# A change to a kernel

A Trainium2 kernel in Tile. Each change is traced through the code before it is run; then its result is given, and at the end why.

## The inputs

From the reference program:

~~~python
D_MODEL = 2048
BATCH = 1
SEQ = 256
DEPTH = 1
D_FF = 5632
EPS = 1e-6
SSM_WIDTH = 1024
SSM_GROUP = 16
SSM_GROUPS = SSM_WIDTH // SSM_GROUP
SSM_STATE = 64
DT_MIN = 1e-3
DT_MAX = 1e-1
N_HEADS = 16
N_KV = 4
HEADS_PER_KV = N_HEADS // N_KV
HEAD_DIM = 64
CMP_LEN = 32
CMP_STRIDE = 16
CMP_HID = 256
SEL_BLOCK = 64
N_SEL = 16
WINDOW = 512
Q_BLOCK = 128
SEL_FORCE = 1e4
NEG_INF = -1e30
N_BUCKETS = 32
MAX_DIST = 1024
Q_COLS = N_HEADS * HEAD_DIM
KV_COLS = N_KV * HEAD_DIM
NSA_GATE_COLS = 3 * N_HEADS
IN_COLS = SSM_WIDTH + Q_COLS + 6 * KV_COLS + NSA_GATE_COLS + 2 * D_MODEL
kernel_name = "hybrid_s5_nsa_macaron_block"
~~~

The reference program's inputs, by name, type and shape:

~~~text
x: float32 [1, 256, 2048]
ffn1_pre_g: float32 [1, 2048]
ffn1_w_gate: float32 [1, 2048, 5632]
ffn1_w_up: float32 [1, 2048, 5632]
ffn1_w_down: float32 [1, 5632, 2048]
ffn1_post_g: float32 [1, 2048]
mix_pre_g: float32 [1, 2048]
w_in: float32 [1, 2048, 7728]
ssm_a_re: float32 [1, 64, 64]
ssm_a_im: float32 [1, 64, 64]
ssm_log_dt: float32 [1, 64]
ssm_b_re: float32 [1, 64, 64, 16]
ssm_b_im: float32 [1, 64, 64, 16]
ssm_c_re: float32 [1, 64, 16, 64]
ssm_c_im: float32 [1, 64, 16, 64]
ssm_d: float32 [1, 1024]
ssm_glu_w1: float32 [1, 1024, 2048]
ssm_glu_w2: float32 [1, 1024, 2048]
cmp_pos: float32 [1, 32, 64]
cmp_k_w1: float32 [1, 2048, 256]
cmp_k_w2: float32 [1, 256, 64]
cmp_v_w1: float32 [1, 2048, 256]
cmp_v_w2: float32 [1, 256, 64]
nsa_w_o: float32 [1, 1024, 2048]
w_out: float32 [1, 2048, 2048]
mix_post_g: float32 [1, 2048]
ffn2_pre_g: float32 [1, 2048]
ffn2_w_gate: float32 [1, 2048, 5632]
ffn2_w_up: float32 [1, 2048, 5632]
ffn2_w_down: float32 [1, 5632, 2048]
ffn2_post_g: float32 [1, 2048]
rel_bias: float32 [32, 16]
~~~

## The kernel

This version passes the check below. Parts that the changes do not touch are left out, as marked.

~~~python
import math
from contextlib import ExitStack, nullcontext
import numpy as np
import concourse.bass as bass
import concourse.tile as tile
from concourse import bacc, mybir
from concourse.bass_utils import run_bass_kernel_spmd
F32 = mybir.dt.float32
F32R = mybir.dt.float32r
I32 = mybir.dt.int32
AF = mybir.ActivationFunctionType
ALU = mybir.AluOpType
AX = mybir.AxisListType
PSUM = bass.MemoryType.PSUM
DRAM = bass.MemoryType.DRAM
D = 2048
DFF = 5632
NT = 2
KD = D // 128
NBD = D // 512
KF = DFF // 128
NBF = DFF // 512
NQ = 8
EPS = 1e-6
NEG = -1e30
FAST_BLOCKS = {"ffn1": range(5, 10), "ffn2": range(1, 10)}
FAST_PAIRS = (1, 3, 5)
DOWN_FAST = (8, 9, 10, 11, 12, 13)
DOWN_MAIN = [0, 1, 2, 3, 8, 4, 9, 5, 6, 10, 7, 11, 14, 15, 12, 16, 13, 17]
DOWN_ORDER = (DOWN_MAIN + [18, 19, 20, 21], DOWN_MAIN)
DOWN_KEPT = (18, 19, 20, 21)
RAW_BUFS = 5
SPLIT_BUFS = 4
AHEAD = 3
WORK_BUFS = 13
ACC_BUFS = 4
LAG = 3
GATE_ORDER = (1, 2, 3, 0)
EARLY_GATES = 3
OPENING = [(0, 0), 1, 2, (0, 1), (1, 0), 3, (0, 2), (1, 1), 4, (0, 3), (1, 2), (1, 3)]
ORDER = {5: 1, 6: 2, 7: 3}
MAGIC = 12582912.0
# ... lines 43 to 47 left out
GELU_C = math.sqrt(2.0 / math.pi)
BUCKET_STARTS = list(range(16)) + [16, 21, 27, 35, 46, 59, 77, 99, 128, 166, 216, 256]
class Stream:
    def __init__(self, tc, pool, items):
        self.nc = tc.nc
        self.tc = tc
        self.rest = None
        self.pool = pool
        self.items = items
        self.loads = [i for i, x in enumerate(items) if x[0] is not None]
        self.sums_pool = None
        self.raw = {}
        self.parts = {}
        self.alloc = {}
        self.rounded = []
        self.pos = 0
        self.loaded = 0
        self.freed = 0
        self.split = 0
    def load(self, n):
        while self.loaded < min(self.freed + RAW_BUFS, len(self.loads)) and self.loads[self.loaded] < n:
            i = self.loads[self.loaded]
            ap, k, c = self.items[i][:3]
            t = self.pool.tile([128, 1024], F32, name="raw", tag="raw", bufs=RAW_BUFS)
            self.nc.sync.dma_start(t[:, : k * c], ap)
            self.raw[i] = t[:, : k * c].rearrange("p (k c) -> p k c", k=k)
            self.loaded += 1
    def _parts(self, r, hl):
        nc = self.nc
        k, c = r.shape[1:]
        h, l = (x[:, : k * c].rearrange("p (k c) -> p k c", k=k) for x in hl)
        with self.behind(self.rounded[-1] if self.rounded else None):
            self.rounded.append(nc.scalar.activation(h, r, AF.Copy).ins)
        with self.behind(self.rest):
            self.rest = nc.vector.tensor_tensor(l, r, h.bitcast(F32), op=ALU.subtract).ins
        return h, l
    def behind(self, ins):
        return nullcontext() if ins is None else self.tc.issue_after(ins)
    def _pair(self):
        return [self.pool.tile([128, 1024], F32R, name=n, tag=n, bufs=SPLIT_BUFS) for n in ("hi", "lo")]
    def _split(self):
        V = self.nc.vector
        i = self.split
        _, k, c, group, kind = self.items[i]
        if kind is None:
            if group is None:
                hl = self._pair()
            elif group in self.alloc:
                t = self.alloc[group]()
                hl = [t[:, :1024], t[:, 1024:]]
            else:
                return False
            self.parts[i] = self._parts(self.raw.pop(i), hl)
            self.freed += 1
        elif kind == 0:
            if self.sums_pool is None:
                return False
            x, y = self.raw[i], self.raw[i + 1]
            self.sums = self.sums_pool.tile([128, 4, 512], F32, name="sums", tag="sums", bufs=1)
            V.tensor_tensor(self.sums[:, 0:2], x, y[:, 1:2].to_broadcast([128, 2, 512]), op=ALU.add)
            self.parts[i] = self._parts(x, self._pair())
        elif kind == 1:
            x, y = self.raw.pop(i - 1), self.raw.pop(i)
            t = self.sums
            V.tensor_tensor(t[:, 2], t[:, 0], x[:, 1], op=ALU.add)
            V.tensor_tensor(t[:, 3], t[:, 2], y[:, 0], op=ALU.add)
            hl = [self.sums_pool.tile([128, 512], F32R, name=n, tag=n, bufs=2) for n in ("hi1", "lo1")]
            self.parts[i] = self._parts(y[:, 0:1], hl)
            self.freed += 2
        else:
            self.parts[i] = self._parts(self.sums[:, 2 * kind - 4:2 * kind - 2], self._pair())
        self.split += 1
        return True
    def next(self):
        i = self.pos
        self.pos += 1
        while self.split < min(i + AHEAD + 1, len(self.items)):
            self.load(i + RAW_BUFS + AHEAD + 1)
            if not self._split():
                break
        self.load(i + RAW_BUFS + AHEAD + 1)
        return self.parts.pop(i)
class Spaces:
    def __init__(self, single, sums):
        self.single, self.sums = single, sums
        self.n = 0
    def tile(self, shape, dtype, name, tag, bufs):
        if name == "sums":
            return self.sums
        self.n += 1
        return self.single[:, (self.n - 1) % 2]
def body(tc, a):
    nc = tc.nc
    V, S, G, T = nc.vector, nc.scalar, nc.gpsimd, nc.tensor
    es = ExitStack()
    cp = es.enter_context(tc.tile_pool(name="const", bufs=1))
    st = es.enter_context(tc.tile_pool(name="stage", bufs=4))
    ap_ = es.enter_context(tc.tile_pool(name="act", bufs=1))
    wk = es.enter_context(tc.tile_pool(name="work", bufs=WORK_BUFS))
    dp = es.enter_context(tc.tile_pool(name="scratch", bufs=1, space=DRAM))
    ps = es.enter_context(tc.tile_pool(name="acc", bufs=ACC_BUFS, space=PSUM))
    xp = es.enter_context(tc.tile_pool(name="xp", bufs=8 - ACC_BUFS, space=PSUM))
    def work(dt=F32):
        return wk.tile([128, 512], dt, name="wk", tag="wk")
    ident = cp.tile([128, 128], F32, name="ident")
    G.memset(ident, 1.0)
    G.affine_select(out=ident, in_=ident, compare_op=ALU.is_equal, fill=0.0, base=0,
                    pattern=[[-1, 128]], channel_multiplier=1)
    mhalf = cp.tile([128, 1], F32, name="mhalf")
    V.memset(mhalf, -0.5)
    S.activation(cp.tile([128, 1], F32, name="ready"), mhalf, AF.Copy)
    items = []
    def queue(ap, first=None, last=None, held=0):
        n = ap.shape[0]
        for i in range(n):
            group = first if first and SPLIT_BUFS <= i < 8 else last if i >= n - held else None
            items.append((ap[i], 2, ap.shape[2] // 2, group, None))
    def queue_fast(ap, first, blocks):
        n = 0
        for nb in range(NBF):
            for q in range(16):
                fast = nb in blocks and q // 2 in FAST_PAIRS
                group = first if SPLIT_BUFS <= n < 8 else None
                items.append((ap[n], 2, 512, group, q % 2 if fast else None))
                n += 1
                if fast and q % 2:
                    items.extend((None, 2, 512, None, kind) for kind in (2, 3))
    def queue_out(ap, order, kept, fast, last):
        n = 0
        for half in range(2):
            for q in order[half]:
                for c in range(2):
                    items.append((ap[n], 2, 512, None, c if q in fast else None))
                    n += 1
                if q in fast:
                    items.extend((None, 2, 512, None, kind) for kind in (2, 3))
        for _ in range(2 * len(kept)):
            items.append((ap[n], 2, 512, last, None))
            n += 1
# ... lines 187 to 193 left out
    queue(a["w_o"])
    queue(a["w_out"], last="l2", held=8)
    queue_fast(a["ffn2_gu"], "f3", FAST_BLOCKS["ffn2"])
    queue_out(a["ffn2_d"], DOWN_ORDER, DOWN_KEPT, DOWN_FAST, "l3")
    stream = Stream(tc, st, items)
    xs = {}
    def load_x(t, c):
        xs[t, c] = work()
        nc.sync.dma_start(xs[t, c], a["x"][t * 128:(t + 1) * 128, c * 512:(c + 1) * 512])
    gains = cp.tile([128, 3, KD], F32, name="gains")
    nc.scalar.dma_start(gains, a["gains"])
# ... lines 205 to 210 left out
    def pump(n=1):
        for _ in range(n):
            if background:
                background.pop(0)()
    def block(lhs, nk, width=512, tick=None, held=0, between=None, behind=None, lag=0):
        acc = [ps.tile([128, 512], F32, name="acc", tag="acc") for _ in range(NT)]
        def products(parts, kk, t):
            wh, wl = parts
            for k in range(wh.shape[1]):
                lh, ll = lhs(t, kk + k)
                o = acc[t][:, :width]
                T.matmul(o, lh, wh[:, k, :], start=kk + k == 0, stop=False)
                T.matmul(o, lh, wl[:, k, :], start=False, stop=False)
                last_product[0] = T.matmul(o, ll, wh[:, k, :], start=False, stop=kk + k == nk - 1).ins
        kk = 0
        kept = []
        late = []
        while kk < nk:
            parts = stream.next()
            products(parts, kk, 0)
            if kk < nk - held:
                late.append((parts, kk))
                if len(late) > lag:
                    products(*late.pop(0), 1)
            else:
                kept.append((parts, kk))
                if late:
                    products(*late.pop(0), 1)
            kk += parts[0].shape[1]
            if tick is not None:
                tick(kk)
        for x in late:
            products(*x, 1)
        if held:
            if between is not None:
                between(acc)
            for n, (parts, k0) in enumerate(kept):
                ins = behind(n) if behind is not None else None
                with tc.issue_after(ins) if ins is not None else nullcontext():
                    products(parts, k0, 1)
        return acc
    def keep(name):
        pool = tc.tile_pool(name=name, bufs=1, reuse_waits="tile")
        pl = pool.__enter__()
        stream.alloc[name] = lambda: pl.tile([128, 2048], F32R, name="kept", tag="kept", bufs=8)
        return pool
    spare = [xp]
    def transpose4(src, cols=128, n=4):
        pool = spare[0]
        p = pool.tile([128, n, 128], F32, name="xp", tag=pool.name)
        for k in range(n):
            last_transpose[0] = T.transpose(p[:, k, :], src[:, k * cols:(k + 1) * cols], ident).ins
        return p
    last_transpose = [None]
    last_product = [None]
    act_h = [None] * NT
    act_l = [None] * NT
    def new_act(t):
        act_h[t] = ap_.tile([128, KD, 128], F32R, name=f"ah{t}", tag=f"ah{t}")
        act_l[t] = ap_.tile([128, KD, 128], F32R, name=f"al{t}", tag=f"al{t}")
    def act(t, kk):
        return act_h[t][:, kk, :], act_l[t][:, kk, :]
    def to_act(nat, t, c, gain):
        p = transpose4(nat)
        if gain is None:
            s = slice(4 * c, 4 * c + 4)
            S.activation(act_h[t][:, s, :], p, AF.Copy, scale=0.25)
            V.scalar_tensor_tensor(act_l[t][:, s, :], p, 0.25, act_h[t][:, s, :].bitcast(F32),
                                   op0=ALU.mult, op1=ALU.subtract)
            return
        for k in range(4):
            kk = 4 * c + k
            g = gains[:, gain, kk:kk + 1]
            S.activation(act_h[t][:, kk, :], p[:, k, :], AF.Copy, scale=g)
            V.scalar_tensor_tensor(act_l[t][:, kk, :], p[:, k, :], g, act_h[t][:, kk, :].bitcast(F32),
                                   op0=ALU.mult, op1=ALU.subtract)
    def square_sum(src, dst):
        j = work()
        S.activation(j, src, AF.Square, accum_out=dst)
    def rms_factor(sums, nm):
        s1 = cp.tile([128, 1], F32, name=nm + "s", tag=nm + "s")
        r = cp.tile([128, 1], F32, name=nm, tag=nm)
        V.tensor_reduce(s1, sums, axis=AX.X, op=ALU.add)
        V.tensor_scalar(s1, s1, 1.0 / D, EPS, op0=ALU.mult, op1=ALU.add)
        G.tensor_tensor(r, s1, mhalf, op=ALU.pow)
        return r
    def stats(nm):
        return [cp.tile([128, 4], F32, name=f"{nm}{t}", tag=f"{nm}{t}") for t in range(NT)]
    class Post:
        def __init__(self, gain_ap, half, resid, dst, nxt, nm):
            self.g, self.half, self.resid, self.dst, self.nxt, self.nm = gain_ap, half, resid, dst, nxt, nm
            self.ss = stats("po" + nm)
            self.tmp = [[None] * 4 for _ in range(NT)]
            self.res = [[None] * 4 for _ in range(NT)]
            self.r = [None] * NT
            self.part = [None] * NT
            self.rn = [None] * NT
            self.moved = [[] for _ in range(NT)]
            self.gb = {}
            self.ssn = stats("pr" + nm) if nxt is not None else None
        def gain(self, nb, pool=None):
            self.gb[nb] = pool.tile([128, 512], F32, name="gb", tag="gb", bufs=2) if pool else work()
            nc.sync.dma_start(self.gb[nb], self.g[0:1, nb * 512:(nb + 1) * 512].partition_broadcast(128))
        def take(self, x, nb, t, pool=None):
            j = pool.tile([128, 512], F32, name="junk", tag="junk", bufs=1) if pool else work()
            S.activation(j, x, AF.Square, accum_out=self.ss[t][:, nb:nb + 1])
            self.tmp[t][nb] = x if pool else work()
            f = 4.0 if self.half else 1.0
            behind = nullcontext()
            if nb == NBD - 2:
                self.part[t] = cp.tile([128, 1], F32, name=f"rs{self.nm}{t}", tag=f"rs{self.nm}{t}")
                V.tensor_reduce(self.part[t], self.ss[t][:, :nb + 1], axis=AX.X, op=ALU.add)
                V.tensor_scalar(self.part[t], self.part[t], f / D, f * EPS, op0=ALU.mult, op1=ALU.add)
            if nb == NBD - 1:
                self.r[t] = cp.tile([128, 1], F32, name=f"rp{self.nm}{t}", tag=f"rp{self.nm}{t}")
                behind = tc.issue_after(V.scalar_tensor_tensor(
                    self.r[t], self.ss[t][:, nb:nb + 1], f / D, self.part[t], op0=ALU.mult, op1=ALU.add).ins)
                G.tensor_tensor(self.r[t], self.r[t], mhalf, op=ALU.pow)
            with behind:
                V.tensor_tensor(self.tmp[t][nb], x, self.gb[nb], op=ALU.mult)
        def load_resid(self, t):
            for c in range(4):
                self.res[t][c] = work()
                nc.sync.dma_start(self.res[t][c], self.resid[t * 128:(t + 1) * 128, c * 512:(c + 1) * 512])
        def steps(self, t):
            if self.nxt is not None:
                new_act(t)
            for c in range(4):
                res = self.res[t][c]
                rs = slice(t * 128, (t + 1) * 128)
                cs = slice(c * 512, (c + 1) * 512)
                h = self.tmp[t][c]
                V.scalar_tensor_tensor(h, h, self.r[t], res, op0=ALU.mult, op1=ALU.add)
                nc.sync.dma_start(self.dst[rs, cs], h)
                if self.nxt is not None:
                    to_act(h, t, c, self.nxt)
                    self.moved[t].append(last_transpose[0])
                yield
            if self.nxt is not None:
                for c in range(4):
                    square_sum(self.tmp[t][c], self.ssn[t][:, c:c + 1])
                self.rn[t] = rms_factor(self.ssn[t], f"rn{self.nm}{t}")
    def run(gen):
        for _ in gen:
            pass
    def project_plain(lhs, nk, post, held, tick=None):
        for nb in range(NBD):
            post.gain(nb)
            if nb < NBD - 1:
                acc = block(lhs, nk, tick=tick)
                post.take(acc[0], nb, 0)
                post.take(acc[1], nb, 1)
            else:
                post.load_resid(0)
                def between(acc):
                    post.take(acc[0], nb, 0)
                    run(post.steps(0))
                    post.load_resid(1)
                def behind(n):
                    c = ORDER.get(n)
                    return post.moved[0][c] if c is not None and post.moved[0] else None
                acc = block(lhs, nk, tick=tick, held=held, between=between, behind=behind)
                post.take(acc[1], nb, 1)
        return post.steps(1)
    def first_block(name, gen):
        pool = keep(name)
        def tick(kk):
            next(gen, None)
        acc = block(act, KD, held=KD, tick=tick, between=lambda acc: run(gen))
        pool.__exit__(None, None, None)
        return acc
    def fast_left(sources, place):
        for i0, n, part in sources:
            def whole(t, j):
                w = work()[:, :n * 128].rearrange("p (n c) -> p n c", n=n)
                x, y = part(t, j)
                V.tensor_tensor(w, x.bitcast(F32), y.bitcast(F32), op=ALU.add)
                return w
# ... lines 389 to 392 left out
            V.tensor_tensor(a12, a12, a11, op=ALU.add)
            for j, x in enumerate((a22, a11, a21, a12)):
                h, l = place(j, i0, n)
                S.activation(h, x, AF.Copy)
                V.tensor_tensor(l, x, h.bitcast(F32), op=ALU.subtract)
    def fast_left_act(pool):
        step = 2 * (FAST_PAIRS[1] - FAST_PAIRS[0])
        def part(t, j):
            ks = slice(2 * FAST_PAIRS[0] + j, 2 * FAST_PAIRS[-1] + j + 1, step)
            return act_h[t][:, ks], act_l[t][:, ks]
        n = len(FAST_PAIRS)
        h, l = (pool.tile([128, 4, n, 128], F32R, name=nm) for nm in ("sh", "sl"))
        fast_left([(0, n, part)], lambda j, i, n: (h[:, j, i:i + n], l[:, j, i:i + n]))
        return lambda j, i: (h[:, j, i], l[:, j, i])
    class Both:
        def __init__(self, own, other, lhs, left, fast):
            self.other, self.lhs, self.left, self.fast = other, lhs, left, fast
            self.o = [[self.bank(own) for _ in range(2)] for _ in range(NT)]
            self.f = None
            self.started = set()
        def bank(self, pool):
            return pool.tile([128, 512], F32, name="bank", tag=pool.name)
        def product(self, key, out, lhs, w, j, last):
            (lh, ll), (wh, wl) = lhs, w
            T.matmul(out, lh, wh[:, j, :], start=key not in self.started, stop=False)
            T.matmul(out, lh, wl[:, j, :], start=False, stop=False)
            last_product[0] = T.matmul(out, ll, wh[:, j, :], start=False, stop=last).ins
            self.started.add(key)
        def half(self, parts, q, t, c, last):
            for j in range(2):
                self.product((t, c), self.o[t][c], self.lhs(t, 2 * q + j), parts, j, last and j == 1)
        def pairs(self, order, after, open_end=False):
            n_fast = sum(q in self.fast for q in order)
            for n, q in enumerate(order):
                if q in self.fast:
                    n_fast -= 1
                    self.fast_pair(q, n_fast == 0)
                else:
                    for c in range(2):
                        parts = stream.next()
                        for t in range(NT):
                            self.half(parts, q, t, c, q == order[-1] and not open_end)
                if n + 1 in after:
                    after[n + 1]()
        def fast_pair(self, q, end):
            if self.f is None:
                self.f = {i: self.bank(self.other) for i in (1, 5, 6, 7)}
            f, o, lhs, product = self.f, self.o, self.lhs, self.product
            i = self.fast.index(q)
            s1, s2, s3, s4 = (self.left(j, i) for j in range(4))
            w = stream.next()
            product(1, f[1], lhs(0, 2 * q), w, 0, end)
            product((0, 1), o[0][1], s4, w, 1, False)
            w = stream.next()
            product((0, 0), o[0][0], lhs(0, 2 * q + 1), w, 0, False)
            w = stream.next()
            product(5, f[5], s1, w, 0, end)
            product(7, f[7], s3, w, 1, end)
            w = stream.next()
            product(6, f[6], s2, w, 0, end)
            product((1, 0), o[1][0], lhs(1, 2 * q + 1), w, 1, False)
            if end:
                q1, w6, c12, c22 = (work() for _ in range(4))
                S.activation(q1, f[1], AF.Copy)
                V.tensor_tensor(w6, f[6], q1, op=ALU.add)
                V.tensor_tensor(c12, f[5], w6, op=ALU.subtract)
                V.tensor_tensor(w6, f[7], w6, op=ALU.add)
                V.tensor_tensor(c22, f[5], w6, op=ALU.subtract)
                self.sums = (q1, c12), (w6, c22)
        def total(self, t, c):
            x = self.sums[t][c]
            V.tensor_tensor(x, self.o[t][c], x, op=ALU.add)
            return x
    def both(left, own, other, after):
        b = Both(own, other, act, left, FAST_PAIRS)
        b.pairs(range(8), {FAST_PAIRS[-1] + 2: after})
        c = [[b.total(t, j) for j in range(2)] for t in range(NT)]
        return (c[0][0], c[1][0]), (c[0][1], c[1][1])
    def project(lhs, order, kept, fast, left, post, banks, pool, after):
        for half in range(2):
            nbs = (2 * half, 2 * half + 1)
            for nb in nbs:
                post.gain(nb, pool)
            b = Both(*banks, lhs, left, fast)
            spare[0] = banks[1]
            b.pairs(order[half], after[half], open_end=half == 1)
            if half == 0:
                for t in range(NT):
                    for c, nb in enumerate(nbs):
                        post.take(b.total(t, c), nb, t, pool)
                banks = banks[::-1]
        post.load_resid(0)
        held = []
        for c, nb in enumerate(nbs):
            for q in kept:
                parts = stream.next()
                held.append((parts, q, c))
                b.half(parts, q, 0, c, q == kept[-1])
            post.take(b.total(0, c), nb, 0, pool)
        run(post.steps(0))
        post.load_resid(1)
        for n, (parts, q, c) in enumerate(held):
            m = ORDER.get(n)
            ins = post.moved[0][m] if m is not None and post.moved[0] else None
            with tc.issue_after(ins) if ins is not None else nullcontext():
                b.half(parts, q, 1, c, q == kept[-1])
            if q == kept[-1]:
                post.take(b.total(1, c), nbs[c], 1, pool)
        spare[0] = xp
        return post.steps(1)
    def ffn(name, rr, gen, post, last, tables=False):
        g0 = first_block(name, gen) if gen is not None else opening(name)
        pools = []
        def open_pool(nm):
            pools.append(tc.tile_pool(name=nm, bufs=1, reuse_waits="tile"))
            return pools[-1].__enter__()
        hp = first_pool = open_pool("hTa")
        pre = [None]
        if tables:
            pre[0] = tc.tile_pool(name="pre", bufs=1, reuse_waits="tile")
            with tc.issue_after(stream.rounded[9]):
                s5_tables(pre[0].__enter__())
        hT = []
        pend = []
        def tick(kk):
            if kk == 8 and pend:
                pend.pop()()
            pump(1 + (kk % 8 == 0))
        def finish(nb, hs):
            def f():
                nonlocal hp
                if nb == 8:
                    hp = open_pool("hTb")
                x = hp.tile([128, NT, 2, 4, 128], F32R, name="hT", tag="hT", bufs=3 if nb >= 8 else 8)
                hT.append(x)
                for t in range(NT):
                    p = transpose4(hs[t])
                    S.activation(x[:, t, 0], p, AF.Copy)
                    V.tensor_tensor(x[:, t, 1], p, x[:, t, 0].bitcast(F32), op=ALU.subtract)
            return f
        fast = FAST_BLOCKS["ffn1" if tables else "ffn2"]
        left = fp = None
        for nb in range(NBF):
            if nb in fast:
                def after(nb=nb):
                    if nb == fast[-1]:
                        fp.__exit__(None, None, None)
                        stream.sums_pool = None
                    if pend:
                        pend.pop()()
# ... lines 543 to 546 left out
            else:
                g = g0 if nb == 0 else block(act, KD, tick=tick)
                def tick_u(kk, nb=nb):
                    nonlocal left, fp
                    pump(1 + (kk % 8 == 0))
                    if nb + 1 == fast[0] and kk == (16 if tables else 4):
                        if tables:
                            pump(len(background))
                            pre[0].__exit__(None, None, None)
                        fp = tc.tile_pool(name="fast", bufs=1, reuse_waits="tile")
                        stream.sums_pool = fp.__enter__()
                        left = fast_left_act(stream.sums_pool)
                u = block(act, KD, tick=tick_u)
            hs = []
            for t in range(NT):
                sg = work()
                h = work()
                S.activation(sg, g[t], AF.Silu, scale=rr(t))
                V.scalar_tensor_tensor(h, u[t], rr(t), sg, op0=ALU.mult, op1=ALU.mult)
                hs.append(h)
            pend.append(finish(nb, hs))
        def lhs(t, kk):
            x = hT[kk // 4]
            return x[:, t, 0, kk % 4, :], x[:, t, 1, kk % 4, :]
        stream.alloc[last] = lambda: first_pool.tile(
            [128, NT, 2, 4, 128], F32R, name="hT", tag="hT", bufs=8).rearrange("p t h k c -> p (t h k c)")
        spaces = [ap_.tile([128, KD, 128], F32R, name=n, tag=n) for n in ("ah0", "al0", "ah1", "al1")]
        sums = spaces[1].bitcast(F32).rearrange("p (j k) c -> p j (k c)", j=4)
        stream.sums_pool = Spaces(spaces[0][:, :8].rearrange("p (j k) c -> p j (k c)", j=2), sums)
        n0 = DOWN_FAST[0] // 2
        def source(i, n):
            x = hT[n0 + i // 2]
            ks = lambda j: slice(2 * (i % 2) + j, 2 * (i % 2) + 2 * n, 2)
            return i, n, lambda t, j: (x[:, t, 0, ks(j)], x[:, t, 1, ks(j)])
        def place(j, i, n):
            if j == 2:
                return source(i, n)[2](1, 0)
            j = min(j, 2)
            if i == 5:
                return spaces[0][:, 8 + j:9 + j], spaces[0][:, 11 + j:12 + j]
            return tuple(x[:, 3 * i + j:3 * i + 3 * n - 2 + j:3] for x in spaces[2:])
        def dleft(j, i):
            return tuple(x[:, 0] for x in place(j, i, 1))
        gp = open_pool("gain")
        fast_left([source(0, 2)], place)
        gen2 = project(lhs, DOWN_ORDER, DOWN_KEPT, DOWN_FAST, dleft, post, (xp, ps), gp,
                       ({2: pend.pop(), 4: lambda: fast_left([source(2, 2)], place),
                         6: lambda: fast_left([source(4, 1), source(5, 1)], place)}, {}))
        stream.sums_pool = None
        for p in reversed(pools):
            p.__exit__(None, None, None)
        return gen2
    ar = cp.tile([128, 32], F32, name="ar")
    ai2 = cp.tile([128, 2, 32], F32, name="ai2")
    cor = cp.tile([128, 32], F32, name="cor")
    coi2 = cp.tile([128, 2, 32], F32, name="coi2")
    a4r2 = cp.tile([128, 2, 32], F32, name="a4r2")
    a4i2 = cp.tile([128, 2, 32], F32, name="a4i2")
    def s5_params():
# ... lines 606 to 643 left out
        S.activation(t1, t3, AF.Sin)
        S.activation(t2, t3, AF.Sin, scale=0.5)
        tt(t2, t2, t2, op=ALU.mult)
        ts(t2, t2, -2.0, None, op0=ALU.mult)
# ... lines 648 to 667 left out
        yr, yi = w2[:, 1, :], w2[:, 2, :]
        for step in range(2):
            orr = yr if step == 0 else a4r2[:, 0, :]
            oi = yi if step == 0 else a4i2[:, 1, :]
            tt(t0, xr, xr, op=ALU.mult)
            tt(t1, xi, xi, op=ALU.mult)
# ... lines 674 to 679 left out
    def bc(x, ct, two):
        x = x[:, :, 4 * ct:4 * ct + 4] if two else x[:, 4 * ct:4 * ct + 4].unsqueeze(1).to_broadcast([128, 2, 4])
        return x.unsqueeze(3).to_broadcast([128, 2, 4, 32])
    in_dram = dp.tile([8, 128, 1024], F32, name="s5in")
    out_dram = dp.tile([8, 128, 1536], F32, name="s5out")
    def s5_tables(sp_):
        dsk = sp_.tile([128, 8], F32, name="dsk")
        nc.scalar.dma_start(dsk, a["ssm_d"])
        hzs = [sp_.tile([128, 4, 128], F32, name=f"hz{i}") for i in range(2)]
        for z in hzs:
            G.memset(z, 0.0)
        fold = sp_.tile([128, 32], F32, name="fold")
# ... lines 692 to 694 left out
        t12 = sp_.tile([128, 2, 2, 4, 32], F32, name="t12")
        t1, t2 = t12[:, 0], t12[:, 1]
        state = {}
        def loads(ct):
            for nm in ("b", "c"):
                w = sp_.tile([128, 2, 4, 32], F32, name="ld", tag="ld" + nm, bufs=1)
                nc.scalar.dma_start(w.rearrange("p r q c -> p (r q c)"), a["ssm_" + nm][ct])
                state[nm] = w
            state["bd"] = sp_.tile([128, 2, 4, 4, 32], F32, name="bd")
            state["gb"] = sp_.tile([128, 2, 4, 5, 32], F32, name="gb")
            b0, bd, gb = state["b"], state["bd"], state["gb"]
            V.tensor_tensor(t1, b0, bc(cor, ct, False), op=ALU.mult)
            V.tensor_tensor(t2, b0[:, ::-1], bc(coi2, ct, True), op=ALU.mult)
            V.tensor_tensor(bd[:, :, :, 3, :], t1, t2, op=ALU.add)
            V.tensor_copy(gb[:, 0, :, 0, :], state["c"][:, 0])
            V.tensor_scalar(gb[:, 1, :, 0, :], state["c"][:, 1], -1.0, None, op0=ALU.mult)
        def b_power(ct, j):
            bd = state["bd"]
            src = bd[:, :, :, j + 1, :]
            V.tensor_tensor(t1, src, bc(ar, ct, False), op=ALU.mult)
            V.tensor_tensor(t2, src[:, ::-1], bc(ai2, ct, True), op=ALU.mult)
            V.tensor_tensor(bd[:, :, :, j, :], t1, t2, op=ALU.add)
        def c_power(ct, k):
            gb = state["gb"]
            src = gb[:, :, :, k - 1, :]
            V.tensor_tensor(t1, src, bc(ar, ct, False), op=ALU.mult)
            V.tensor_tensor(t2, src[:, ::-1], bc(ai2, ct, True), op=ALU.mult)
            V.tensor_tensor(gb[:, :, :, k, :], t1, t2, op=ALU.subtract)
        def into(ct):
            bt = sp_.tile([128, 2, 512], F32, name="bt")
            for r in range(2):
                p = transpose4(state["bd"][:, r].rearrange("p q j c -> p (q j c)"))
                S.activation(bt[:, r], p, AF.Copy)
            nc.scalar.dma_start(in_dram[ct], bt.rearrange("p r s -> p (r s)"))
        def out_of(ct):
            bd, gb = state["bd"], state["gb"]
            hz = hzs[ct % 2]
            hp = xp.tile([128, 4, 32], F32, name="xp", tag="xp")
            for q in range(4):
                for r in range(2):
                    T.matmul(hp[32 * q:32 * q + 32], bd[:, r, q, 3, :],
                             gb[:, r, q, 0:4, :], start=r == 0, stop=r == 1, tile_position=(0, 32 * q))
            hs = sp_.tile([128, 4, 32], F32, name="hs")
            V.scalar_tensor_tensor(hs[:, 0, :], fold, dsk[:, ct:ct + 1], hp[:, 0, :], op0=ALU.mult, op1=ALU.add)
# ... lines 739 to 744 left out
            for r in range(2):
                nc.scalar.dma_start(od[:, r], gb[:, r, :, 1:5, :].rearrange("p q k c -> p q (k c)"))
            nc.scalar.dma_start(od[:, 2], hz)
        start = stream.rounded[7]
        def at_start(f):
            with tc.issue_after(start):
                f()
        background.append(lambda: at_start(s5_params))
        background.append(bias_table)
        for ct in range(8):
            background.append(lambda ct=ct: loads(ct) if ct else at_start(lambda: loads(0)))
            for j in (2, 1, 0):
                background.append(lambda ct=ct, j=j: b_power(ct, j))
            background.append(lambda ct=ct: into(ct))
            for k in range(1, 5):
                background.append(lambda ct=ct, k=k: c_power(ct, k))
            background.append(lambda ct=ct: out_of(ct))
    rb_one = dp.tile([16, 384], F32, name="rb_one")
    rb_dram = dp.tile([128, 16 * 384], F32, name="rb")
# ... lines 764 to 776 left out
    h1 = dp.tile([256, D], F32, name="h1")
    h2 = dp.tile([256, D], F32, name="h2")
    sig_dram = dp.tile([256, D - 512], F32, name="sig")
    def mixer(name, rr, gen, post, last):
        acc0 = first_block(name, gen)
        es_mix = ExitStack()
        mp = es_mix.enter_context(tc.tile_pool(name="mix", bufs=1, reuse_waits="tile"))
        yth = mp.tile([128, 8, 256], F32R, name="yth")
        ytl = mp.tile([128, 8, 256], F32R, name="ytl")
        qs = mp.tile([128, NQ, 2, 256], F32R, name="qs")
        kh = mp.tile([128, 2, 2, 2, 256], F32R, name="kh")
        kl = mp.tile([128, 2, 2, 2, 256], F32R, name="kl")
        for hf in range(2):
            G.memset(kl[64 - 64 * hf:128 - 64 * hf, :, hf].bitcast(F32), 0.0)
        vN = mp.tile([128, NT, 512], F32, name="vN")
        gates = [mp.tile([128, 48], F32, name=f"gates{t}") for t in range(NT)]
        def tick(kk):
            pump()
        def natural(acc, t, n=512):
            w = work()
            S.activation(w[:, :n], acc[t][:, :n], AF.Copy, scale=rr(t))
            return w
        ssm = tc.tile_pool(name="ssm", bufs=1, reuse_waits="tile")
        sm = ssm.__enter__()
        urel = sm.tile([128, 8, 4, 64], F32, name="urel")
        st8 = sm.tile([128, 2, 32, 65], F32, name="st8")
        G.memset(st8[:, :, :, 0], 0.0)
        for b in range(2):
            acc = acc0 if b == 0 else block(act, KD)
            for t in range(NT):
                p = transpose4(natural(acc, t))
                for q in range(4):
                    x = p[32 * q:32 * q + 32].rearrange("p c (n j) -> p c j n", j=4)
                    for j in range(4):
# ... lines 811 to 813 left out
                        else:
                            S.activation(o, x[:, :, j, :], AF.Copy)
        def table(src, n):
            w = sm.tile([128, 1536], F32, name="tab", tag="tab", bufs=2)
            nc.scalar.dma_start(w[:, :n], src)
            return w
        def s5_in(ct):
            bt = table(in_dram[ct], 1024)[:, :1024].rearrange("p (r q s) -> p r q s", r=2, q=4)
            sp = xp.tile([128, 2, 4, 64], F32, name="xp", tag="xp")
            for r in range(2):
                for q in range(4):
                    T.matmul(sp[:, r, q, :], bt[:, r, q, :], urel[:, ct, q, :], start=True, stop=True)
            S.activation(st8[:, :, 4 * ct:4 * ct + 4, 1:65], sp, AF.Copy)
        def scan(n0, n1):
            for n in range(n0, n1):
                w = sm.tile([128, 2, 2, 32], F32, name="sc", tag="sc", bufs=2)
                x = st8[:, :, :, n]
                y = st8[:, :, :, n + 1]
                G.tensor_tensor(w[:, 0], x, a4r2, op=ALU.mult)
                G.tensor_tensor(w[:, 1], x[:, ::-1], a4i2, op=ALU.mult)
                G.tensor_tensor(y, y, w[:, 0], op=ALU.add)
                G.tensor_tensor(y, y, w[:, 1], op=ALU.add)
        yps = []
        def s5_out(ct):
            tab = table(out_dram[ct], 1536).rearrange("p (r q k) -> p r q k", r=3, q=4)
            if ct % 2 == 0:
                yps.append(xp.tile([128, 2, 2, 128], F32, name="xp", tag="xp"))
            for qh in range(2):
                for r in range(3):
                    for q2 in range(2):
                        q = 2 * qh + q2
                        T.matmul(yps[-1][64 * q2:64 * q2 + 64, ct % 2, qh, :],
                                 st8[:, r, 4 * ct + q, 0:64] if r < 2 else urel[:, ct, q, :],
                                 tab[:, r, q, :], start=r == 0, stop=r == 2, tile_position=(0, 64 * q2))
        def s5_gelu(cp2):
            yp = yps.pop(0)
            yw, y2 = work(), work()
            S.activation(yw, yp.rearrange("p a b (i c) -> p i a b c", i=4), AF.Copy)
            gelu2(yw, y2)
            p = transpose4(yw).rearrange("p i (q n) -> p i q n", q=2)
            ks = slice(2 * cp2, 2 * cp2 + 2)
            oh, ol = (x[:, ks].rearrange("p q (n i) -> p i q n", i=4) for x in (yth, ytl))
            S.activation(oh, p, AF.Copy, scale=0.5)
            V.scalar_tensor_tensor(ol, p, 0.5, oh.bitcast(F32), op0=ALU.mult, op1=ALU.subtract)
        def gelu2(y, t):
            S.activation(t, y, AF.Square)
            V.tensor_scalar(t, t, GELU_C * 0.044715, GELU_C, op0=ALU.mult, op1=ALU.add)
            V.tensor_tensor(t, t, y, op=ALU.mult)
            S.activation(t, t, AF.Tanh)
            V.scalar_tensor_tensor(y, t, 1.0, y, op0=ALU.add, op1=ALU.mult)
        for ct in range(8):
            background.append(lambda ct=ct: s5_in(ct))
        for n0 in range(0, 64, 4):
            background.append(lambda n0=n0: scan(n0, n0 + 4))
        def readout(c2):
            with tc.issue_after(last_product[0]):
                for ct in (2 * c2, 2 * c2 + 1):
                    s5_out(ct)
        acc = block(act, KD, tick=tick)
        for t in range(NT):
            p = transpose4(natural(acc, t))
            ts = slice(t * 128, (t + 1) * 128)
            for hf in range(2):
                own, other = (slice(64 * o, 64 * o + 64) for o in (hf, 1 - hf))
# ... lines 878 to 906 left out
        def gate(ab_acc):
            sg = []
            for t in range(NT):
                sg.append(work())
                S.activation(sg[t], ab_acc[t], AF.Tanh, scale=rh[t])
            return sg
        def sig_place(nb, t):
            return sig_dram[t * 128:(t + 1) * 128, (nb - 1) * 512:nb * 512]
        def gate_b(nb):
            sg = gate(block(act, KD, tick=tick))
            if nb:
                for t in range(NT):
                    nc.sync.dma_start(sig_place(nb, t), sg[t])
            return sg
        for i, nb in enumerate(GATE_ORDER[:EARLY_GATES]):
# ... lines 922 to 929 left out
        nsa = tc.tile_pool(name="nsa", bufs=1, reuse_waits="tile")
        npl = nsa.__enter__()
        tb = npl.tile([128, 16, 256], F32, name="tb")
        nc.scalar.dma_start(tb, bass.AP(tensor=rb_dram.tensor, offset=rb_dram.offset + 127,
                                        ap=[[16 * 384 - 1, 128], [384, 16], [1, 256]]))
        t31 = npl.tile([128, 1], F32, name="t31")
        G.memset(t31, 1.0)
        G.affine_select(out=t31, in_=t31, compare_op=ALU.is_ge, fill=0.0, base=-31,
                        pattern=[[0, 1]], channel_multiplier=1)
        pos = npl.tile([128, 16], F32, name="pos")
        nc.scalar.dma_start(pos, a["cmp_pos"])
        w2c = npl.tile([128, 2, 2, 64], F32, name="w2c")
# ... lines 942 to 944 left out
        kcT = npl.tile([128, 4, 2, 16], F32R, name="kcT")
        G.memset(kcT.bitcast(F32), 0.0)
        vcN = npl.tile([128, 4, 64], F32, name="vcN")
        G.memset(vcN, 0.0)
        pcT = [npl.tile([128, 4, 128], F32, name=f"pcT{t}") for t in range(NT)]
        def four():
            return npl.tile([128, 1024], F32, name="four", tag="four", bufs=4)
        flats = []
        hps = []
        def flatten(w):
            flats.append(four()[:, :960].rearrange("p (k g i) -> p k g i", k=16, g=4))
            k0 = kvc[w]
            src = bass.AP(tensor=k0.tensor, offset=k0.offset, ap=[list(k0.ap[0]), [1, 16], [128, 4], [8, 15]])
            G.tensor_tensor(flats[w], src, pos.unsqueeze(2).unsqueeze(3).to_broadcast([128, 16, 4, 15]), op=ALU.add)
        def hidden(c):
            wt = [four().rearrange("p (k m) -> p k m", k=4) for _ in range(2)]
            for w in range(2):
                nc.scalar.dma_start(wt[w], a["cmp_w1"][w, c])
            if not hps:
                hps.append(xp.tile([128, 256], F32, name="xp", tag="xp"))
            for k in range(4):
                for w in range(2):
                    T.matmul(hps[0][64 * w:64 * w + 60], flats[w][:, 4 * c + k].rearrange("p g i -> p (g i)"),
                             wt[w][:, k, :], start=c == 0 and k == 0, stop=c == 3 and k == 3,
                             tile_position=(0, 64 * w))
        def compressed():
            hw = npl.tile([128, 512], F32, name="two", tag="two", bufs=1)
# ... lines 972 to 981 left out
            kp = xp.tile([128, 2, 16], F32, name="xp", tag="xp")
# ... lines 983 to 991 left out
            vp = xp.tile([128, 64], F32, name="xp", tag="xp")
# ... lines 993 to 997 left out
        def cmp_branch(t):
# ... lines 999 to 1005 left out
            sp = xp.tile([128, 16, 2, 16], F32, name="xp", tag="xp")
# ... lines 1007 to 1026 left out
        def probs(pr, t, hf):
# ... lines 1028 to 1031 left out
            sp = xp.tile([128, 2, 256], F32, name="xp", tag="xp")
            if hf == 0:
                pieces[pr, t] = four().rearrange("p (h b s) -> p h b s", h=2, b=2)
            P = pieces[pr, t][:, hf]
            sx = npl.tile([128, 4], F32, name="sx", tag="sx", bufs=4)
# ... lines 1037 to 1049 left out
        def values(pr, t):
            aa, j = pr // 4, pr % 4
            op = xp.tile([128, 128], F32, name="xp", tag="xp")
            PP = pieces.pop((pr, t))
# ... lines 1054 to 1056 left out
            for hf, _ in halves:
                p = xp.tile([128, 2, 2, 128], F32, name="xp", tag="xp")
# ... lines 1059 to 1091 left out
        for nb in GATE_ORDER[EARLY_GATES:]:
            sg_b = gate_b(nb)
        def ylhs(t, kk):
            return yth[:, kk, t * 128:(t + 1) * 128], ytl[:, kk, t * 128:(t + 1) * 128]
        def olhs(t, kk):
            return qs[:, kk, 0, t * 128:(t + 1) * 128], qs[:, kk, 1, t * 128:(t + 1) * 128]
        ya = []
        for nb in range(NBD):
# ... lines 1100 to 1115 left out
        def tick2(kk):
            if kk == 4 and pend:
                pend.pop()()
        for nb in range(NBD):
# ... lines 1120 to 1129 left out
            def fin(nb=nb, w2=w2):
                for t in range(NT):
                    to_act(w2[t], t, nb, None)
# ... lines 1133 to 1140 left out
    def rr_half(r, nm):
        h = cp.tile([128, 1], F32, name=nm, tag=nm)
        V.tensor_scalar(h, r, 0.5, None, op0=ALU.mult)
        return h
    ss0 = stats("ss0")
    r0 = [None] * NT
    def opening(name):
        for t in range(NT):
            new_act(t)
        def lhs(t, kk):
            c = kk // 4
            if t == 0 and kk % 4 == 2:
                if c < 3:
                    to_act(xs[0, c + 1], 0, c + 1, 0)
                to_act(xs[1, c], 1, c, 0)
            return act(t, kk)
        to_act(xs[0, 0], 0, 0, 0)
        pool = keep(name)
        acc = block(lhs, KD, lag=LAG)
        with tc.issue_after(stream.rounded[9]):
            for t in range(NT):
                for c in range(4):
                    square_sum(xs[t, c], ss0[t][:, c:c + 1])
                r0[t] = rms_factor(ss0[t], f"r0{t}")
        pool.__exit__(None, None, None)
        return acc
# ... lines 1167 to 1173 left out
def _tiles(w, width=512):
    k, n = w.shape
    w = w.reshape(k // 256, 2, 128, n // width, width)
    return np.ascontiguousarray(w.transpose(3, 0, 2, 1, 4)).reshape(-1, 128, 2 * width)
def _merge(parts, nb):
    parts = [p.reshape(nb, -1, 128, 1024) for p in parts]
    return np.ascontiguousarray(np.concatenate(parts, axis=1)).reshape(-1, 128, 1024)
def _pairs(w, blocks):
    w = w.reshape(NBF, 2, 8, 128, 2, 512).copy()
    for nb in blocks:
        x = w[nb].transpose(1, 0, 2, 3, 4).copy()
        for q in FAST_PAIRS:
            b11, b21, b12, b22 = (x[q, c, :, k].copy() for c in range(2) for k in range(2))
            x[q, 0, :, 0], x[q, 0, :, 1], x[q, 1, :, 0], x[q, 1, :, 1] = b11, b22, b21, b12
        w[nb] = x.reshape(w[nb].shape)
    return np.ascontiguousarray(w).reshape(-1, 128, 1024)
def _halves(w, order, kept, fast):
    w = w.reshape(NBD, -1, 128, 2, 512)
    out = []
    for half in range(2):
        for q in order[half]:
            x, y = w[2 * half, q], w[2 * half + 1, q]
            if q in fast:
                x, y = np.stack([x[:, 0], y[:, 1]], axis=1), np.stack([x[:, 1], y[:, 0]], axis=1)
            out += [x, y]
    out += [w[2 + c, q] for c in range(2) for q in kept]
    return np.ascontiguousarray(np.stack(out)).reshape(-1, 128, 1024)
def _block_diag(x):
    z = np.zeros((8, 2, 64, 4, 2, 16), x.dtype)
    x = x.reshape(8, 4, 2, 64, 16)
    for gp in range(2):
        z[:, gp, :, :, gp, :] = x[:, :, gp].transpose(0, 2, 1, 3)
    return z.reshape(8, 128, 4, 32)
# ... lines 1207 to 1220 left out
    ssm, q, kc, vc, ks, vs, kw, vw, gn, ga, gb = (w[:, cut[j]:cut[j + 1]] for j in range(11))
# ... lines 1222 to 1242 left out
        axis=2)).reshape(8, 128, 256)
# ... lines 1244 to 1251 left out
def kernel(**inputs):
    nc = bacc.Bacc("TRN2", target_bir_lowering=False, num_devices=1)
    arrays = {f"in_{k}": v for k, v in layout(inputs).items()}
    a = {k[3:]: nc.dram_tensor(k, v.shape, mybir.dt.from_np(v.dtype), kind="ExternalInput").ap()
         for k, v in arrays.items()}
    a["out"] = nc.dram_tensor("out", (256, D), F32, kind="ExternalOutput").ap()
    with tile.TileContext(nc, schedule_with_timeline_sim=True) as tc:
        body(tc, a)
    r = run_bass_kernel_spmd(nc, [arrays], core_ids=[0])
    return np.asarray(r.results[0]["out"]).reshape(1, 256, D)
~~~

## The check

Each version is built for the chip and then run in the instruction-level simulator with its race detector on. The run must end, and the outputs must be finite and agree with the reference within bounds. A version can fail by a data race, a semaphore race, a deadlock, NaN or inf, wrong values, a read of memory that it has not written, or a refusal by the build. The simulator fills memory that was never written with NaN and refuses most reads of bytes that still belong to an earlier tile. Tile gives a tile its slot at its first write; tiles of one tag take their slots in the order in which the code first writes them, while other ready work may be reordered; a deadlock over slots is found when the kernel is built.

## Change 1, to the kernel above

~~~diff
--- before.py
+++ after.py
@@ -290,12 +290,12 @@
     def rms_factor(sums, nm):
         s1 = cp.tile([128, 1], F32, name=nm + "s", tag=nm + "s")
         r = cp.tile([128, 1], F32, name=nm, tag=nm)
-        V.tensor_reduce(s1, sums, axis=AX.X, op=ALU.add)
+        V.tensor_reduce(s1, sums[:, :NBD], axis=AX.X, op=ALU.add)
         V.tensor_scalar(s1, s1, 1.0 / D, EPS, op0=ALU.mult, op1=ALU.add)
         G.tensor_tensor(r, s1, mhalf, op=ALU.pow)
         return r
     def stats(nm):
-        return [cp.tile([128, 4], F32, name=f"{nm}{t}", tag=f"{nm}{t}") for t in range(NT)]
+        return [cp.tile([128, 5], F32, name=f"{nm}{t}", tag=f"{nm}{t}") for t in range(NT)]
     class Post:
         def __init__(self, gain_ap, half, resid, dst, nxt, nm):
             self.g, self.half, self.resid, self.dst, self.nxt, self.nm = gain_ap, half, resid, dst, nxt, nm
@@ -328,6 +328,41 @@
                 G.tensor_tensor(self.r[t], self.r[t], mhalf, op=ALU.pow)
             with behind:
                 V.tensor_tensor(self.tmp[t][nb], x, self.gb[nb], op=ALU.mult)
+        def take_last(self, halves, t, pool):
+            nb = NBD - 1
+            f = 4.0 if self.half else 1.0
+            j = pool.tile([128, 512], F32, name="junk", tag="junk", bufs=1)
+            for i, total in enumerate(halves):
+                x, cs = total()
+                S.activation(j[:, cs], x[:, cs], AF.Square, accum_out=self.ss[t][:, nb + i:nb + i + 1])
+            r = self.r[t] = cp.tile([128, 1], F32, name=f"rp{self.nm}{t}", tag=f"rp{self.nm}{t}")
+            for i, y in enumerate((self.part[t], r)):
+                ins = V.scalar_tensor_tensor(y, self.ss[t][:, nb + i:nb + i + 1], f / D, self.part[t],
+                                             op0=ALU.mult, op1=ALU.add).ins
+            G.tensor_tensor(r, r, mhalf, op=ALU.pow)
+            self.tmp[t][nb] = x
+            with tc.issue_after(ins):
+                V.tensor_tensor(x, x, self.gb[nb], op=ALU.mult)
+        def last_steps(self, t):
+            late = []
+            rs = slice(t * 128, (t + 1) * 128)
+            for c in range(4):
+                h, res = self.tmp[t][c], self.res[t][c]
+                step = 512 if c in (1, 2) else 256
+                for k in range(0, 512, step):
+                    ks = slice(k, k + step)
+                    dst = self.dst[rs, c * 512 + k:c * 512 + k + step]
+                    if c == 0:
+                        S.activation(h[:, ks], h[:, ks], AF.Copy, scale=self.r[t])
+                        G.tensor_tensor(h[:, ks], h[:, ks], res[:, ks], op=ALU.add)
+                        late.append((dst, h[:, ks]))
+                    else:
+                        V.scalar_tensor_tensor(h[:, ks], h[:, ks], self.r[t], res[:, ks],
+                                               op0=ALU.mult, op1=ALU.add)
+                        nc.sync.dma_start(dst, h[:, ks])
+                yield
+            for x in late:
+                nc.scalar.dma_start(*x)
         def load_resid(self, t):
             for c in range(4):
                 self.res[t][c] = work()
@@ -463,6 +498,13 @@
             x = self.sums[t][c]
             V.tensor_tensor(x, self.o[t][c], x, op=ALU.add)
             return x
+        def last_half(self, parts, q, t, c):
+            self.half(parts, q, t, c, True)
+            out, x = self.o[t][c], self.sums[t][c]
+            def total(cs):
+                V.tensor_tensor(x[:, cs], out[:, cs], x[:, cs], op=ALU.add)
+                return x, cs
+            return [lambda cs=cs: total(cs) for cs in (slice(0, 256), slice(256, 512))]
     def both(left, own, other, after):
         b = Both(own, other, act, left, FAST_PAIRS)
         b.pairs(range(8), {FAST_PAIRS[-1] + 2: after})
@@ -494,12 +536,15 @@
         for n, (parts, q, c) in enumerate(held):
             m = ORDER.get(n)
             ins = post.moved[0][m] if m is not None and post.moved[0] else None
+            if post.nxt is None and n == len(held) - 1:
+                post.take_last(b.last_half(parts, q, 1, c), 1, pool)
+                continue
             with tc.issue_after(ins) if ins is not None else nullcontext():
                 b.half(parts, q, 1, c, q == kept[-1])
             if q == kept[-1]:
                 post.take(b.total(1, c), nbs[c], 1, pool)
         spare[0] = xp
-        return post.steps(1)
+        return post.last_steps(1) if post.nxt is None else post.steps(1)
     def ffn(name, rr, gen, post, last, tables=False):
         g0 = first_block(name, gen) if gen is not None else opening(name)
         pools = []
~~~

### Trace

1. The diff, hunk by hunk.
 - `rms_factor` reduces `sums[:, :NBD]`, so columns 0..3.
 - `stats` makes [128,5] tiles in pool `const`, same tags.
 - New `Post.take_last` touches `junk` (pool `gain`), `ss[t]` columns 3 and 4, `part[t]`, tag `rp..`, `tmp[t][3]` and `gb[3]`.
 - New `Post.last_steps` works on `tmp`, `res`, `r` and DRAM `dst`, on ScalarE, GpSimd and VectorE, with output DMAs on sync and scalar.
 - New `Both.last_half` issues the final products into bank `o[t][c]` and returns two closures over `sums[t][c]`.
 - `project` takes that path for n = 7 when `post.nxt is None`, and returns `last_steps(1)`.

2. Stats width. Could the fifth column be read unwritten? `take` reads `self.ss[t][:, :nb + 1]` at nb = 2 (columns 0..2) and column 3 at nb = 3. `rms_factor` used to reduce the whole tile, and now stops at column 3; `square_sum` writes `c:c + 1` for c = 0..3 in both `steps` and `opening`. Column 4 is read only in `take_last`, at i = 1, after the Square with `accum_out=...nb + 1:nb + 2` writes it. Every printed reader is covered. A row grows from 16 to 20 bytes, which is negligible.

3. Which iteration reaches `take_last`? `kept` is (18, 19, 20, 21), so `held` has 8 entries: n = 0..3 are c = 0, n = 4..7 are c = 1. At n = 3, q = 21 and `post.take(b.total(1, 0), 2, 1, pool)` runs with nb = 2 = NBD-2, creating `part[1]` = f/D·(s0+s1+s2) + f·EPS. At n = 7, q = 21, c = 1, `take_last` runs with t = 1. `nb = NBD - 1` = 3 equals `nbs[1]` in half 1. So `part[1]` exists and is filled before use. The `continue` skips only the old half, total and take for that entry, which the new calls replace. The skipped `issue_after` had nothing to attach: `moved[0]` is appended only when `nxt` is not None, so `ins` was None.

4. The products. `last_half` calls `self.half(parts, q, t, c, True)`. With j = 0, stop is False; with j = 1, stop is True. Six matmuls go to `o[1][1]`, as before. The key (1,1) was put in `started` by regular pairs, so `start` is False and the accumulated bank is kept. All six are traced before the first closure is called inside `take_last`, so the VectorE read of `out[:, 0:256]` follows the last matmul through a tracked dependency. Could a bank collision arise? Only VectorE reads that bank afterwards; ScalarE squares the SBUF sum. The Trainium skill's PSUM page forbids two engines in one bank and quadrant together, and no later matmul goes to `o[1][1]`.

5. The sums. `self.sums[1][1]` is `c22`, a `work()` tile that `fast_pair` filled across 512 columns at `end` in half 1. First closure: `x[:, 0:256] = out[:, 0:256] + x[:, 0:256]`; second: 256..511. Does late binding spoil the slices? `lambda cs=cs` binds each one, and each call returns its own `cs`. Every column gets the PSUM part added exactly once. One operand is PSUM and one SBUF, which VectorE allows.

6. Squares. `j[:, cs]` is written in two disjoint halves and never read. The `junk` tag has one slot; the previous junk tile has its only access in `take` and frees. ScalarE reads x columns 0..255 while VectorE may write 256..511: separate bytes. Column 3 receives the first half's sum, column 4 the second half's. Each `accum_out` belongs to its own instruction.

7. The factor, by hand. i = 0: `part = ss3·f/D + part`, in place on [128,1], same index read and written. i = 1: `r = ss4·f/D + part`, with the updated part. So r = f/D·(s0+s1+s2+s3a+s3b) + f·EPS, the old formula. Is the same-engine read-after-write of `part` safe? The Trainium skill's VectorE page warns that the DRAIN after every DVE op does not secure it; the framework tracks tile accesses and emits that wait, as for the `part` pair in `take`. The GpSimd pow then rewrites r, ordered through the tile. `part[1]` has no later reader, so changing it harms nothing.

8. The gain multiply. `V.tensor_tensor(x, x, self.gb[nb])` covers all of x after both Squares have read it; program tracing puts those reads first, so the write waits on ScalarE. `issue_after(ins)` refers to the second scalar_tensor_tensor, earlier on VectorE and not dependent on this multiply. Is there a cycle? ins needs ss4, which needs Square 2, which needs total 2, which needs the matmuls. None needs the multiply.

9. `last_steps`, c = 0. `tmp[1][0]` is the half-0 sum times its gain, in SBUF because `take` with a pool stores `x` itself. ScalarE writes `h·r` in place with a [128,1] scale, then GpSimd adds `res`, all SBUF and F32. Halves k = 0 and 256 cover 512. The result is h·r + res, the old expression up to rounding. r has had its pow applied and was written before the read. c = 1, 2: one 512 step. c = 3: k = 0, 256, with destination columns 1536..1791 and 1792..2047. For c = 0 the destinations are 0..255 and 256..511. Rows are 128..255. No overlap with the t = 0 rows.

10. The late DMAs. They come after the last `yield`. Does the generator get exhausted? The final caller is in left-out lines of `body`; `run` iterates to StopIteration, and the old `steps` likewise held code after its loop. The caller cannot be settled from print, but a caller that stopped at exactly four values would be unusual. The DMA reads `h[:, ks]` after the GpSimd add, and scalar is a DMA issuer that needs no cast here.

11. Slots and pools. `ffn` exits `gain`, `hTa` and `hTb` before `last_steps` runs. That generator uses only `work` tiles (`tmp`, `res`) and `r` from `const`; `junk` and `gb` are used earlier, inside `project`. Count for `wk` (13): four half-0 sums, four half-1 sums and four `res[0]` make 12. `load_resid(1)` then needs 3 slots beyond the free one, which `run(post.steps(0))`, traced earlier, releases. Those steps need only t = 0 accumulators, ready before the held products. The change allocates no extra work tile, so no slot cycle appears.

12. Other `Post` users. With `nxt` set, `project` keeps `steps(1)` and the old loop; `project_plain` is unchanged. `rp{nm}1` is allocated once, since `take` with nb = 3, t = 1 is skipped. Each held pair's kept buffers get their last read in the same place as before.

13. Weighing. Values, order, space and operand rules all close. The riskiest new access is the split sum of `c22` with ScalarE reading one half beside VectorE writing the other, followed by the full in-place gain multiply. It closes on the disjoint `cs` slices and the tracked read-before-write on x. The residue of doubt is the unseen caller of the last generator. The forecast is a pass.

Verdict before the run: it passes the check (chance of passing: 90 in 100).

### Result

The version passed the check. It also gave the right result on a Trainium2 chip.

## Why change 1 passed

A near version read memory that it had not written, or went out of bounds:

~~~text
RuntimeError: Attempt to read data for sbuf tensor ss00_121 (id: 28) accessed memory that's partially uninitialized
~~~

From that version to this one:

~~~diff
--- before.py
+++ after.py
@@ -291,5 +291,5 @@
         s1 = cp.tile([128, 1], F32, name=nm + "s", tag=nm + "s")
         r = cp.tile([128, 1], F32, name=nm, tag=nm)
-        V.tensor_reduce(s1, sums, axis=AX.X, op=ALU.add)
+        V.tensor_reduce(s1, sums[:, :NBD], axis=AX.X, op=ALU.add)
         V.tensor_scalar(s1, s1, 1.0 / D, EPS, op0=ALU.mult, op1=ALU.add)
         G.tensor_tensor(r, s1, mhalf, op=ALU.pow)
@@ -500,16 +500,10 @@
             return x
         def last_half(self, parts, q, t, c):
-            wh, wl = parts
+            self.half(parts, q, t, c, True)
             out, x = self.o[t][c], self.sums[t][c]
-            def part(cs):
-                for j in range(2):
-                    self.product((t, c), out[:, cs], self.lhs(t, 2 * q + j), (wh[:, :, cs], wl[:, :, cs]), j, j == 1)
             def total(cs):
                 V.tensor_tensor(x[:, cs], out[:, cs], x[:, cs], op=ALU.add)
                 return x, cs
-            halves = [slice(0, 256), slice(256, 512)]
-            for cs in halves:
-                part(cs)
-            return [lambda cs=cs: total(cs) for cs in halves]
+            return [lambda cs=cs: total(cs) for cs in (slice(0, 256), slice(256, 512))]
     def both(left, own, other, after):
         b = Both(own, other, act, left, FAST_PAIRS)
~~~

The change widens every `stats` tile to [128, 5], while only `take_last` ever writes column 4, for t = 1 of the `Post` whose `nxt` is None. Every other printed reader must therefore stop at column 3. `rms_factor` is the one that took the whole tile, and `V.tensor_reduce(s1, sums[:, :NBD], axis=AX.X, op=ALU.add)` now reads NBD = 2048 // 512 = 4 columns. In `opening`, `square_sum` fills exactly `ss0[t][:, c:c + 1]` for c = 0..3.

The near version kept `V.tensor_reduce(s1, sums, ...)`. Its message names `ss00_121`, the t = 0 tile of `stats("ss0")`, as partially uninitialized. Four columns were written and five read. The rule, no read of unwritten memory, comes from the stated check and the message; the column counts come from the code.

In the final block, `take_last` reads column 3 into `part[1]` and column 4 into `r`, each after its Square wrote it. Both use the same `f / D`, so the factor equals the old one up to rounding. The two `total` slices, 0..255 and 256..511, add the PSUM sum once per column, after all six matmuls of `self.half(parts, q, t, c, True)`.

The near version also split those matmuls by columns. Its message says nothing about that form; whether it works is not run.

The trace in hindsight. Step 2 decided it: it matched the five columns against each printed reader and closed on `sums[:, :NBD]`, the very line the near version lacked.

Step 11 is false in "Those steps need only t = 0 accumulators": `tmp[0][2]` and `tmp[0][3]` come from `q1` and `c12`, which also read banks `f[1]`, `f[5]` and `f[6]`. These are complete before the held products, so its finding stands.

Step 10 rested on a guess about a left-out caller ("would be unusual"). The right output settles that the late DMAs were issued. The pass also bears out step 11's finding that no slot deadlock arises. Step 13 ranked the split sum as riskiest, though the near version's run failed on the statistics width.

To carry over. When a change widens a shared statistics tile for one user, check each reader that takes the whole tile against the columns its own writers fill.
